# A change to a kernel

A Trainium2 kernel in raw Bass. Each change is traced through the code before it is run; then its result is given, and at the end why.

## The inputs

From the reference program:

~~~python
D_MODEL = 1024
BATCH = 1
SEQ = 256
DEPTH = 2
MLA_HEADS = 8
MLA_NOPE = 64
MLA_ROPE = 32
MLA_V = 64
Q_LORA = 384
KV_LORA = 256
ROPE_BASE = 10000.0
DSA_HEADS = 8
DSA_DIM = 64
IDX_HEADS = 8
IDX_DIM = 32
TOPK_MAX = 256
D_MIX = MLA_HEADS * MLA_V + DSA_HEADS * DSA_DIM
N_EXPERTS = 16
N_GROUPS = 4
EXPERTS_PER_GROUP = N_EXPERTS // N_GROUPS
TOP_K_EXPERTS = 2
GROUP_SCORE_K = 2
D_FF_EXPERT = 512
ALPHA = (2.0 * DEPTH) ** 0.25
BETA = (8.0 * DEPTH) ** -0.25
Q_BLOCK = 128
LN_EPS = 1e-5
RMS_EPS = 1e-6
SPLIT_SIZES = (Q_LORA, KV_LORA, MLA_ROPE, DSA_HEADS * DSA_DIM, DSA_DIM, DSA_DIM,
               IDX_HEADS * IDX_DIM, IDX_DIM, IDX_HEADS)
SPLIT_POINTS = tuple(int(v) for v in np.cumsum(SPLIT_SIZES)[:-1])
IN_COLS = int(sum(SPLIT_SIZES))
DSA_V_START = int(sum(SPLIT_SIZES[:5]))
CTX_LEN = 256
GRID_W = 64
N_EVEN = (DEPTH + 1) // 2
N_ODD = DEPTH // 2
DEEPNORM_ALPHA = (2.0 * DEPTH) ** 0.25
DEEPNORM_BETA = (8.0 * DEPTH) ** -0.25
N_MOD = 9
D_FF = 2816
def setup_inputs(seed=0):
    out = dict(first_inputs(seed))
    for name, value in second_inputs(seed + 1).items():
        if name != "x":
            out[name + "_2"] = value
    return out
def setup_inputs(seed=0):
    import zlib
    import numpy as np
    out = dict(_drawn_inputs(seed))
    spreads = {}
    factors = {'q_norm_g': 8.0,
     'kv_norm_g': 8.0,
     'router_bias': 4.081,
     'ctx_2': 7.544,
     'c_ctx_2': 3.819,
     'ada_b_2': 6.797,
     'gdn_a_log_2': 8.0,
     'gdn_dt_bias_2': 3.738,
     'gdn_out_norm_2': 33.965,
     'cf_dw_bias_2': 8.0,
     'cf_ln_g_2': 34.213,
     'cf_ln_b_2': 32.575,
     'attn_q_norm_2': 24.559,
     'attn_k_norm_2': 29.685}
    for name, (base, spread) in spreads.items():
        noise = np.random.default_rng([zlib.crc32(name.encode()), seed]).standard_normal(out[name].shape)
        drawn = base * np.exp(spread * noise) if base else spread * noise
        out[name] = __import__('jax').numpy.asarray(drawn.astype(out[name].dtype))
    for name, factor in factors.items():
        out[name] = (out[name] * factor).astype(out[name].dtype)
    return out
~~~

## The kernel

This version passes the check below. Parts that the changes do not touch are left out, as marked.

~~~python
from contextlib import ExitStack
import numpy as np
import concourse.bass as bass
from concourse import mybir
F32 = mybir.dt.float32
F32R = mybir.dt.float32r
ALU = mybir.AluOpType
ACT = mybir.ActivationFunctionType
AXX = mybir.AxisListType.X
P = 128
D = 1024
DC = D // P
# ... lines 13 to 26 left out
GH, GD = 4, 128
GCONV, CCONV = 5, 31
CCH = 4
AH, AKV, AD = 8, 2, 128
# ... lines 31 to 38 left out
UNIT = 2048
# ... lines 40 to 52 left out
MOD_GROUP = 4
# ... lines 54 to 78 left out
class Stage:
    def __init__(self, name, base, marks):
        self.name, self.base, self.u0, self.split_units = name, dict(base), None, None
# ... lines 82 to 86 left out
    def unit(self, i):
        return self.u0 + (i if self.split_units is None else self.split_units[i])
    def v(self, eng, name):
        return self.base[eng] + (name if isinstance(name, int) else self.names[eng][name])
    def one(self, eng, name):
        self.seen[eng] += 1
        assert self.names[eng][name] == self.seen[eng], (self.name, eng, name, self.seen[eng])
        return 1
# ... lines 95 to 109 left out
def build(nc, w, out):
    with ExitStack() as ctx:
# ... lines 112 to 145 left out
        HM = sb("HM", [P, DC, N2])
        AREA = 24000
        area = sb("area", [P, AREA])
        ps = ctx.enter_context(nc.psum_tensor("ps", [P, 8, 512], F32))
        pe_done, act_done, dve_done = sem("pe_done"), sem("act_done"), sem("dve_done")
# ... lines 151 to 213 left out
        RT = HM[:, :, T:N2]
        OT1 = HM[:, :, 0:T]
# ... lines 216 to 222 left out
        Zr, AB, Gg, Bb = s.take(4, 512), s.take(4, 16), s.take(4, 8), s.take(4, 8)
# ... lines 224 to 232 left out
        big = [Y[:].rearrange("p a b -> p (a b)"), HM[:].rearrange("p a b -> p (a b)")]
# ... lines 234 to 249 left out
        OT2 = HM[:, :, 0:T]
        now = {"pe": 0, "act": 0, "dve": 0}
        stages, streams, unit_count = {}, [], [0]
        def stage(name, **marks):
            st = Stage(name, now, marks)
            for k in now:
                now[k] += st.total[k]
            stages[name] = st
            return st
        def stream(st, tensor, n, first, step, width=UNIT, split=False):
            if st.u0 is None:
                st.u0 = unit_count[0]
            if not split:
                first += st.base["pe"]
            for c in range(n):
                streams.append((lambda picked, c=c: tensor[c], width, lo_done if split else pe_done, first + c * step))
            unit_count[0] += n
        def out_stage(name, tensor):
            stream(stage(name, pe=DC), tensor, DC // 2, 2, 2)
            count["b"] += DC
        def split_out_stage(name, tensor):
            st = stage(name)
            st.h0, st.x0, st.b0 = count["h"], count["x"], count["b"]
            stream(st, tensor, DC // 2, st.h0 + 2, 2, split=True)
            for c in "hxb":
                count[c] += DC
        def ln_stage(name, logits=False):
            st = stage(name, pe=["parts", "mean", "squares", "var"] + ["logits"] * logits,
                       act=[*[f"sq{k}" for k in range(DC)], "squares", "inverse"] + [f"affine{k}" for k in range(DC * logits)],
# ... lines 279 to 298 left out
        def moe_stage(name, l):
            st = stage(name)
            st.layer, st.u0 = l, unit_count[0]
# ... lines 302 to 310 left out
            order_at[st.u0] = st
            st.split_units = [i for i, u in enumerate(MOE_UNITS) if u[1] < 3]
            st.unit_at = {u: st.u0 + i for i, u in enumerate(MOE_UNITS)}
# ... lines 314 to 321 left out
        def ffn_stage(name, segments, wu, wd, n, modulated=None):
            st = stage(name)
# ... lines 324 to 329 left out
            for m in segments:
                for tensor, n in ((wu[c:c + m], m), (wd[c // 2:(c + m) // 2], m // 2)):
                    stream(st, tensor, n, h + 2, 2, split=True)
# ... lines 333 to 335 left out
        L2_ORDER = [*range(GH, 2 * GH), *range(GH)]
# ... lines 337 to 365 left out
                            both(dve, f"inp{i + 1}")
                        if j == 4:
                            both(pe, f"GC{i + 1}")
                        if j == 5:
                            both(dve, f"dec{i + 1}")
                both(pe, f"V{i}")
                if i < 3:
                    both(pe, f"KK{i + 1}")
                    both(act, f"exp{i + 1}")
                both(act, f"vn{i}")
                both(pe, f"O{i}")
                for d in range(2):
                    act += [f"o{i}.{d}"] * (i % 2 == 0) + [f"eg{i + 1}.{d}"] * (i < 3)
            return dict(pe=pe, act=act, dve=dve)
        sites, site_banks, mod_unit_at, sessions = {}, {}, [], []
        def modulation_site(key, n, banks, first_in=None):
            if first_in:
                sessions.append(first_in)
            q0 = len(mod_unit_at)
            sites[key], site_banks[key] = (q0, n, len(sessions)), banks
            assert n % MOD_GROUP == 0, key
            for q in range(q0, q0 + n):
                mod_unit_at.append(unit_count[0])
                streams.append((lambda picked, q=q: w["ada"][q], UNIT, mod_product, q + 1))
                unit_count[0] += 1
        for l in range(DEPTH):
            n = f"b1.{l}."
            st = stage(n + "in", pe=[f"c{c}" for c in range(14)] + ["rows"], act=[f"c{c}" for c in range(14)] + ["rows"])
            stream(st, w["w_in"][l], 7, 2, 2)
            stream(st, w["w_in_rows"][l], 1, 15, 1, DC * 72)
            stage(n + "rms", pe=["I0", "sums"], act=["sq", "inverse", "R0"])
            modulation_site(n + "rms", 4, (2, 3), n + "rms")
            st = stage(n + "up", pe=[f"c{c}" for c in range(10)] + ["rows"], act=[f"c{c}" for c in range(10)] + ["rows"])
            stream(st, w["w_q_up"][l], 2, 3, 3, 3 * QC * P)
            stream(st, w["w_ukv"][l], 1, 11, 1)
            stage(n + "rope", pe=["I1", "swapped"], act=["R1"])
            modulation_site(n + "rope", 4, (2, 3))
            stage(n + "attend", pe=PE_ORDER1, act=ACT_ORDER1, dve=[x for x in DVE_ORDER1 if x[0] not in "habc"])
            for u, m in MOD_IN_ATTEND.items():
                modulation_site(n + u, m, (6, 7))
            out_stage(n + "out", w["w_o"][l])
            ln_stage(n + "ln1", True)
            modulation_site(n + "ln1", 4, (4, 5))
            st = stage(n + "router", pe=["logits", "turn0", "turn1", "counts", "sides", *[f"got{k}" for k in range(DC)]],
                       act=["exp", "turn0", "turn1", "sides", *[f"got{k}" for k in range(DC)]],
                       dve=["groups", "rest0", "order", "select", "rest1", "gates4", "gates"])
            st.x0 = count["x"]
            count["x"] += DC
            modulation_site(n + "router", 4, (7, 1))
            moe_stage(n + "moe", l)
            ln_stage(n + "ln2")
            modulation_site(n + "ln2", 4, (4, 5), n + "ln2")
        for l in range(DEPTH):
            n = f"b2.{l}."
            ffn_stage(n + "ffn0", FF_SEGS, w["ff_up"][l, 0], w["ff_down"][l, 0], N2, (0, 1))
            ln_stage(n + "ln0")
            if l == 0:
                modulation_site(n + "ln0", 4, (4, 5), n + "ln0")
# ... lines 424 to 436 stand in the diff
                modulation_site(n + "scan", 4, (1, 5), n + "scan")
                stage(n + "merge", pe=["turned"], act=["sq", "inverse"], dve=["sums", "ready"])
                modulation_site(n + "merge", 4, (4, 5))
            else:
                order = [f"q{c}" for c in range(AH)] + [f"k{c}" for c in range(AKV)] + ["v"]
                st = stage(n + "in", pe=order, act=order)
                stream(st, w["attn_in"], 5, 2, 2)
                stream(st, w["attn_v"], 1, 11, 1)
                stage(n + "rms", pe=["sums"] + [f"spread{b}" for b in range(6)], act=[f"sq{b}" for b in range(6)] + ["inverse"],
                      dve=["spread"])
                stage(n + "rope", pe=["swapped"])
                stage(n + "attend", pe=PE_ORDER2, act=ACT_ORDER2, dve=DVE_ORDER2)
            if l == 0:
                split_out_stage(n + "out", w["even_out"])
            else:
                out_stage(n + "out", w["attn_out"])
            ln_stage(n + "ln1")
            if l == 0:
                modulation_site(n + "ln1", 4, (4, 5), n + "ln1")
            ffn_stage(n + "ffn1", FF_SEGS, w["ff_up"][l, 1], w["ff_down"][l, 1], N2 if l < DEPTH - 1 else T, (6, 7))
            ln_stage(n + "ln2")
        assert len(mod_unit_at) == DEPTH * MOD_UNITS, len(mod_unit_at)
        def enter(eng, name):
            st = stages[name]
            if st.base["pe"]:
                eng.wait_ge(pe_done, st.base["pe"])
                eng.wait_ge(act_done, st.base["act"])
                eng.wait_ge(dve_done, st.base["dve"])
            return st
        def fl(ap):
            return ap.rearrange("p h k -> p (h k)")
        def fill_ring(sp):
            picked = None
            for u, (source, width, done, value) in enumerate(streams):
                if u in order_at:
                    n = f"b1.{order_at[u].layer}.router"
                    enter(sp, n)
                    sp.dma_start(SLOTS_, w["slots"]).then_inc(slots_in, 16)
                    sp.wait_ge(dve_done, stages[n].v("dve", "order"))
                    picked = [sp.value_load(group_ids[0:1, 0:1], min_val=0, max_val=GROUPS - 1)]
                if u - FIRST_UNITS in order_at:
                    picked += [sp.value_load(group_ids[0:1, k:k + 1], min_val=0, max_val=GROUPS - 1) for k in range(1, GROUPS)]
                if u >= SLOTS:
                    sp.wait_ge(*streams[u - SLOTS][2:])
                sp.dma_start(ring[:, u % SLOTS, 0:width], source(picked)).then_inc(arrived[u % SLOTS], 16)
        def unit_here(pe, u, i=None):
            value = 16 * (u // SLOTS + 1)
            pe.wait_ge(arrived[u % SLOTS], value if i is None else value + 16 * i)
            return ring[:, u % SLOTS, :]
        def dot(pe, dst, pairs, count=None):
            for n, (a, b) in enumerate(pairs):
                ins = pe.matmul(dst, a, b, start=(n == 0), stop=(n == (count or len(pairs)) - 1))
            return ins
        def three(pe, dst, hi, lo, xh, xl, start, stop):
            pe.matmul(dst, hi, xh, start=start, stop=False, skip_group_check=True)
            pe.matmul(dst, hi, xl, start=False, stop=False, skip_group_check=True)
            return pe.matmul(dst, lo, xh, start=False, stop=stop, skip_group_check=True)
        def split_hi(act, st, j, i):
# ... lines 495 to 501 left out
            act.activation(w_hi[:, j % HALVES, :], ring[:, u % SLOTS, (j % 2) * D:(j % 2 + 1) * D], ACT.Copy)\
# ... lines 503 to 582 left out
        def ffn_act(act, name, l, n, src, xh):
# ... lines 584 to 597 left out
            for k in range(DC if name not in FED else 0):
# ... lines 599 to 604 left out
                act.activation(xh[:, k, 0:n], src[:, k, 0:n], ACT.Copy).then_inc(xhi_done, 1)
# ... lines 606 to 705 left out
        def out_pe(pe, name, src, n):
# ... lines 707 to 709 left out
            for d in range(DC):
                wt = unit_here(pe, st.u0 + d // 2)
                o = (d % 2) * D
                dot(pe, ps[:, d, 0:n], [(wt[:, o + k * P:o + (k + 1) * P], src(k)) for k in range(DC)]).then_inc(pe_done, 1)
# ... lines 714 to 747 left out
        def ln_pe(pe, name, n):
# ... lines 749 to 760 left out
            pe.matmul(ps[:, 2, 0:n], mean_of, row[:, 0, 0:n], start=True, stop=True).then_inc(pe_done, st.one("pe", "mean"))
# ... lines 762 to 764 left out
            for k in range(DC):
                pe.wait_ge(act_done, st.v("act", f"sq{k}"))
# ... lines 767 to 769 left out
            pe.matmul(ps[:, 3, 0:n], mean_of, row[:, 1, 0:n], start=True, stop=True).then_inc(pe_done, st.one("pe", "var"))
# ... lines 771 to 785 left out
        def ln_act(act, link, name, n, g, b, follows=None):
            st = enter(act, name)
            split_first(act, split_hi, follows)
            for k in range(DC):
                act.wait_ge(dve_done, st.v("dve", f"centred{k}"))
                act.activation(SQ[:, k, 0:n], Y[:, k, 0:n], ACT.Square).then_inc(act_done, st.one("act", f"sq{k}"))
            act.wait_ge(pe_done, st.v("pe", "squares"))
            act.activation(row[:, 1, 0:n], ps[:, 1, 0:n], ACT.Copy).then_inc(act_done, st.one("act", "squares"))
            act.wait_ge(pe_done, st.v("pe", "var"))
            power(act, link, row[:, 0, 0:n], row[:, 1, 0:n], ps[:, 3, 0:n], 1.0, col("ln_eps")).then_inc(act_done, st.one("act", "inverse"))
# ... lines 796 to 807 left out
        def ln_dve(dve, link, name, n, follows=None):
# ... lines 809 to 811 left out
            dve.wait_ge(pe_done, st.v("pe", "mean"))
# ... lines 813 to 819 left out
            dve.wait_ge(act_done, st.v("act", "inverse"))
# ... lines 821 to 841 left out
        def folded_act(act, name, n):
            st = stages[name]
            at, feeds = FOLDED[name][0], FOLDED[name][4]
            V_ = VM if feeds else HM
            for k in range(DC):
                act.wait_ge(dve_done, st.v("dve", f"scaled{k}"))
                for part, c in halves_of(n):
                    to = x_hi[:, k, c] if feeds else HM[:, k, c]
                    ins = act.activation(to, V_[:, k, c], ACT.Identity, bias=FOLD[:, at, 1, k, part:part + 1])
                ins.then_inc(xhi_done if feeds else hm_done, 1)
        def folded_dve(dve, name, n):
            st = stages[name]
            at, feeds = FOLDED[name][0], FOLDED[name][4]
            V_ = VM if feeds else HM
# ... lines 856 to 882 left out
        def attend_pe(pe, name, order, scores, mix, block_of, S, PT, RB):
# ... lines 884 to 888 left out
            for step in order:
# ... lines 890 to 916 left out
        def attend_act(act, name, order, heads, S, PT, RB):
            st = enter(act, name)
            flat = ps[:].rearrange("p a b -> p (a b)")
            for step in order:
# ... lines 921 to 929 left out
                elif kind == "P":
                    act.wait_ge(pe_done, st.v("pe", f"T{u}"))
                    ins = act.activation(fl(PT[u % 2]), flat[:, 2048:4096], ACT.Copy)
                else:
                    act.wait_ge(pe_done, st.v("pe", f"B{u}"))
                    ins = act.activation(fl(RB[:, u % 2, :, :]), ps[:, 5, :], ACT.Copy)
# ... lines 936 to 939 left out
        def attend_dve(dve, link, name, order, S, heads, scales, masks, RB, mx, inverse, spread_, outs):
# ... lines 941 to 943 left out
            for step in order:
# ... lines 945 to 947 left out
                elif kind in "ab":
# ... lines 949 to 962 left out
                elif kind == "N":
                    dve.wait_ge(act_done, st.v("act", f"E{u}"))
                    link(dve.reciprocal(inverse, total(u, 0, heads)))
                    out_, in_ = spread_(RB[:, u % 2, :, :], inverse)
# ... lines 967 to 972 left out
        def in1_pe(pe, n):
            st = enter(pe, n)
            for c in range(14):
                wt = unit_here(pe, st.u0 + c // 2)
# ... lines 977 to 979 left out
                dot(pe, ps[:, c % 8, 0:T], [(wt[:, o + k * P:o + (k + 1) * P], X[:, k, 0:T]) for k in range(DC)])\
                    .then_inc(pe_done, st.one("pe", f"c{c}"))
            wt = unit_here(pe, st.u0 + 7)
            pe.wait_ge(act_done, st.v("act", "c7"))
            for t in range(TT):
                ins = dot(pe, ps[:, 6 + t, 0:72], [(X[:, k, t * P:(t + 1) * P], wt[:, k * 72:(k + 1) * 72]) for k in range(DC)])
            ins.then_inc(pe_done, st.one("pe", "rows"))
            pe.drain().then_inc(pe_done, 1)
        def copy_marked(act, st, bank, pairs, mark):
            act.wait_ge(pe_done, st.v("pe", mark))
            for dst, src in pairs:
                ins = act.activation(dst, src, ACT.Copy)
            ins.then_inc(act_done, st.one("act", mark))
        def in1_act(act, n):
# ... lines 994 to 996 left out
            for c, dst in enumerate(plain):
                copy_marked(act, st, c % 8, [(dst, ps[:, c % 8, 0:T])], f"c{c}")
            act.wait_ge(pe_done, st.v("pe", "rows"))
            for t in range(TT):
                act.activation(IW[:, t, :], ps[:, 6 + t, 0:H], ACT.Copy, scale=H ** -0.5)
                ins = act.activation(DV[:, t, :], ps[:, 6 + t, H:H + VD], ACT.Copy)
            ins.then_inc(act_done, st.one("act", "rows"))
            act.drain().then_inc(act_done, 1)
        def rms1_pe(pe, n):
            st = enter(pe, n)
            index_scores(pe, 0).then_inc(pe_done, st.one("pe", "I0"))
            pe.wait_ge(act_done, st.v("act", "sq"))
            dot(pe, ps[:, 0, 0:T], [(mean_of, HM[:, k, 0:T]) for k in range(QC)])
            dot(pe, ps[:, 1, 0:T], [(mean_of, HM[:, QC + k, 0:T]) for k in range(KVC)]).then_inc(pe_done, st.one("pe", "sums"))
            modulation(pe, n, site_banks[n])
            pe.drain().then_inc(pe_done, 1)
        def rms1_act(act, link, n):
            st = enter(act, n)
            act.activation(HM[:, 0:QC, 0:T], QA, ACT.Square)
            act.activation(HM[:, QC:QC + KVC, 0:T], KVA, ACT.Square).then_inc(act_done, st.one("act", "sq"))
            act.wait_ge(pe_done, st.v("pe", "sums"))
            act.activation(row[:, 1, 0:T], ps[:, 0, 0:T], ACT.Ln, scale=float(D) / Q_LORA, bias=col("rms_eps"))
            link(act.activation(row[:, 1, T:N2], ps[:, 1, 0:T], ACT.Ln, scale=float(D) / KV_LORA, bias=col("rms_eps")))
            act.activation(row[:, 0, :], row[:, 1, :], ACT.Exp, scale=-0.5).then_inc(act_done, st.one("act", "inverse"))
# ... lines 1021 to 1023 left out
        def rms1_dve(dve, link, n, l):
            st = enter(dve, n)
            dve.wait_ge(act_done, st.v("act", "inverse"))
# ... lines 1027 to 1031 left out
        def up1_pe(pe, n):
            st = enter(pe, n)
            modulation_kept(pe, n[:-2] + "rms")
            for c in range(6):
                wt = unit_here(pe, st.u0 + c // 3)
                o = (c % 3) * QC * P
                dot(pe, ps[:, c, 0:T], [(wt[:, o + k * P:o + (k + 1) * P], QA[:, k, :]) for k in range(QC)])\
                    .then_inc(pe_done, st.one("pe", f"c{c}"))
            wt = unit_here(pe, st.u0 + 2)
            for c in range(6, 10):
# ... lines 1042 to 1044 left out
                dot(pe, ps[:, c % 8, 0:T], [(wt[:, o + k * P:o + (k + 1) * P], KVA[:, k, :]) for k in range(KVC)])\
                    .then_inc(pe_done, st.one("pe", f"c{c}"))
            pe.wait_ge(act_done, st.v("act", "c3"))
            for t in range(TT):
                ins = dot(pe, ps[:, 2 + t, :], [(KVA[:, k, t * P:(t + 1) * P], wt[:, 1024 + k * 512:1024 + (k + 1) * 512])
# ... lines 1050 to 1052 left out
        def up1_act(act, n):
            st = enter(act, n)
            for c in range(6):
                copy_marked(act, st, c, [(QN[:, c, :] if c < 4 else QR[:, c - 4, :], ps[:, c, 0:T])], f"c{c}")
            for c in range(4):
                copy_marked(act, st, (c + 6) % 8, [(KN[:, c, :], ps[:, (c + 6) % 8, 0:T])], f"c{c + 6}")
            act.wait_ge(pe_done, st.v("pe", "rows"))
            ins = act.activation(V, ps[:, 2:2 + TT, :], ACT.Copy)
# ... lines 1061 to 1075 left out
        def rope1_dve(dve, link, n):
# ... lines 1077 to 1080 left out
            link(dve.tensor_tensor(HM[:, 0:3, 0:T], ps[:, 0:2, :].rearrange("p a (b t) -> p (a b) t", b=2)[:, 0:3, :], outer(con("sin32"), 3), ALU.mult))
            dve.tensor_tensor(QR, QR, HM[:, 0:2, 0:T], ALU.add)
            dve.tensor_tensor(KR, KR, HM[:, 2, 0:T], ALU.add)
# ... lines 1084 to 1104 left out
        def tile(t):
            return slice(t * P, (t + 1) * P)
# ... lines 1107 to 1140 left out
        def spread1(out_, inverse):
            return (out_.rearrange("p b (e d) -> p b e d", e=2),
                    inverse.rearrange("p (e b) -> p b e", e=2).unsqueeze(3).broadcast_to([P, 4, 2, VD]))
        def got_bank(k):
            return k if k < 6 else k - 4
        def router_pe(pe, n):
# ... lines 1147 to 1159 left out
            dot(pe, ps[:, 6, 0:4], [(ones, ing[0]), (ones, ing[1])])
            dot(pe, ps[:, 6, 4:8], [(con("tri0"), ing[0])])
            dot(pe, ps[:, 6, 8:12], [(ones, ing[0]), (con("tri0"), ing[1])]).then_inc(pe_done, st.one("pe", "counts"))
# ... lines 1163 to 1173 left out
            for k in range(DC):
# ... lines 1175 to 1178 left out
                dot(pe, ps[:, got_bank(k), 0:SLOT_N], [(x_[:, t, k * P:(k + 1) * P], S_r[:, t, 0:SLOT_N]) for x_ in (XT_hi, XT_lo) for t in range(TT)])\
                    .then_inc(pe_done, st.one("pe", f"got{k}"))
            pe.drain().then_inc(pe_done, 1)
        def router_act(act, n, follows):
            st = enter(act, n)
            act.activation(row[0:E_N, 0, 0:T], ps[0:E_N, 6, 0:T], ACT.Exp, scale=-1.0).then_inc(act_done, st.one("act", "exp"))
            for k in range(DC):
                act.activation(m_hi[:, k, :], X[:, k, 0:T], ACT.Copy).then_inc(xhi_done, 1)
            for t in range(TT):
                act.wait_ge(pe_done, st.v("pe", f"turn{t}"))
                act.activation(XT_hi[:, t, :].rearrange("p (a b) -> p a b", a=2), ps[:, 2 + 2 * t:4 + 2 * t, :], ACT.Copy)\
                   .then_inc(act_done, st.one("act", f"turn{t}"))
            copy, g = lambda out_, in_: act.activation(out_, in_, ACT.Copy), sites[n][0] // MOD_GROUP
            modulation_rows(act, copy, site_banks[n], g)
            act.wait_ge(pe_done, st.v("pe", "sides"))
            for r, m in enumerate(SIDE_ROWS):
                ins = act.activation(ST_[0:m, r, :], ps[0:m, 7 - r // 2, (r + 1) % 2 * T:((r + 1) % 2 + 1) * T], ACT.Copy)
# ... lines 1196 to 1198 left out
            for k in range(DC):
                act.wait_ge(pe_done, st.v("pe", f"got{k}"))
                act.activation(XG[:, k, :], ps[:, got_bank(k), 0:SLOT_N], ACT.Copy).then_inc(act_done, st.one("act", f"got{k}"))
# ... lines 1202 to 1204 left out
        def router_dve(dve, link, n, l, follows):
# ... lines 1206 to 1244 left out
            sq = lambda i: M4[:, i, :].rearrange("p (a b) -> p a b", a=4)
# ... lines 1246 to 1248 left out
            link(dve.tensor_tensor(sq(1), outer(key, 4), inner(key, 4), ALU.is_gt))
            link(dve.tensor_reduce(place, sq(1), AXX, ALU.add))
            link(dve.tensor_tensor(sq(2), outer(place, 4), inner(con("count4"), 4), ALU.is_equal))
            dve.tensor_tensor(sq(4), sq(2).rearrange("p k g -> p g k"), outer(con("rank_base"), 4), ALU.mult)
            link(dve.tensor_tensor(sq(3), sq(2), outer(con("count4"), 4), ALU.mult))
            link(dve.tensor_reduce(pick_, sq(3), AXX, ALU.add))
            dve.tensor_copy(group_ids[:], pick_).then_inc(dve_done, st.one("dve", "order"))
# ... lines 1256 to 1258 left out
            link(dve.tensor_reduce(base, sq(4), AXX, ALU.add))
# ... lines 1260 to 1289 left out
        def moe_pe(pe, n):
# ... lines 1291 to 1319 left out
            def gates():
# ... lines 1321 to 1326 left out
                for r, (a, m) in enumerate(zip(RANK_AT, SIDE_ROWS)):
                    ins = dot(pe, ps[0:m, 6, 4 * r:4 * r + 4], [(S_[:, t, a:a + m], M4[:, 7, 4 * t:4 * t + 4]) for t in range(TT)])
                ins.then_inc(gates_up, 1)
            def up_third(i):
                if i:
                    pe.wait_ge(third_copied, st.layer * PAIRS + i)
                for hh, kind in enumerate("AB"):
                    wt = unit_here(pe, st.unit_at[kind, 3, i])
                    for q in range(4):
                        k = 4 * hh + q
                        for e in range(2):
                            at = q * N2 + e * T
                            ins = pe.matmul(ps[64 * e:64 * e + 64, 2, 0:T], XG[:, k, SPLIT_SLOTS:SLOT_N], wt[:, at:at + T],
# ... lines 1340 to 1346 left out
            def down_third(i):
                pe.wait_ge(third_copied, st.layer * PAIRS + i + 1)
                wt = unit_here(pe, st.unit_at["D", 3, i])
                for f in range(2):
                    for e in range(2):
                        ins = pe.matmul(ps[64 * e:64 * e + 64, 3, :], HT3[:, i % 2, f, :], wt[:, f * D + e * 512:f * D + (e + 1) * 512],
# ... lines 1353 to 1431 left out
        def moe_act(act, n):
# ... lines 1433 to 1441 left out
            def third_copy(i):
# ... lines 1443 to 1445 left out
                act.activation(HT3[:, i % 2, :, :].rearrange("p a b -> p (a b)"), ps[:, 2, T:T + P], ACT.Copy).then_inc(third_copied, 1)
            for i in range(PAIRS):
# ... lines 1448 to 1456 left out
                if i == 0:
                    act.wait_ge(gates_up, st.layer + 1)
                    act.activation(gate_b[:].rearrange("p (a b) t -> p a (b t)", a=2), ps[:, 4:6, :], ACT.Copy)
                    act.activation(GS, ps[:, 6, 0:12].rearrange("p (a b) -> p a b", b=4), ACT.Copy).then_inc(gates_in, 1)
# ... lines 1461 to 1463 left out
                if i == 0:
                    act.activation(xg_hi[:], XG[:, :, 0:SPLIT_SLOTS], ACT.Copy).then_inc(slots_hi, 1)
# ... lines 1466 to 1469 left out
            act.activation(YR[:, 2, 0:512], ps[:, 3, :], ACT.Copy).then_inc(back_act, 1)
# ... lines 1471 to 1473 left out
            def rows_out(r):
                act.wait_ge(half_used, st.h0 + HALF_AT["D", 1 + r, PAIRS - 1] + 2)
                m = RANK_SLOTS[r]
                act.activation(YR[0:m, r, 0:512], ps[0:m, 2, :], ACT.Copy).then_inc(back_act, 1)
            def copied(i):
                m = RANK_SLOTS[i // PAIRS]
                act.wait_ge(small_turned, st.s0 + i + 1)
                act.activation(e_hi[:, 2 * (i % 2):2 * (i % 2) + 2, 0:m], ps[:, i % 2, 0:T].rearrange("p (a b) -> p a b", a=2)[:, :, 0:m], ACT.Copy)\
# ... lines 1482 to 1579 left out
        def modulation_product(pe, banks, g):
            if g:
                pe.wait_ge(mod_copied, g)
            for r in range(MOD_GROUP):
                wt = unit_here(pe, mod_unit_at[g * MOD_GROUP + r])
                for t in range(4):
                    h, j = divmod(t, 2)
                    ins = pe.matmul(ps[32 * t:32 * t + 32, banks[0], :], cond32[:, 4 * h + r, :], wt[:, t * 512:(t + 1) * 512],
# ... lines 1588 to 1595 left out
            ins.then_inc(mod_turned, 1)
        def modulation_kept(pe, key):
            q0, n, session = sites[key]
            pe.wait_ge(mod_kept, (q0 + n) // MOD_GROUP)
        def modulation_copies(eng, copy, key):
            q0, n, session = sites[key]
            banks = site_banks[key]
            for g in range(q0 // MOD_GROUP, (q0 + n) // MOD_GROUP):
                modulation_rows(eng, copy, banks, g)
                modulation_keep(eng, copy, banks, g)
        def modulation_rows(eng, copy, banks, g):
            eng.wait_ge(mod_product, (g + 1) * MOD_GROUP)
            if g:
                eng.wait_ge(mod_turned, g)
            copy(mod_rows, ps[:, banks[0], :]).then_inc(mod_copied, 1)
        def modulation_keep(eng, copy, banks, g):
            eng.wait_ge(mod_turned, g + 1)
            if g:
                eng.wait_ge(mod_added, g)
            turned = ps[:, banks[1], :].rearrange("p (b h j x) -> p h j b x", b=4, h=2, j=2)
            copy(mod_flat[:, 8 * g:8 * g + 8, :].rearrange("p (j b) e -> p j b e", j=2), turned[:, 0, :, :, 0:2])
            copy(mod_half, turned[:, 1, :, :, 0:2]).then_inc(mod_kept, 1)
        def act_copies(act, key):
            modulation_copies(act, lambda out_, in_: act.activation(out_, in_, ACT.Copy), key)
        def modulation_pool(pool):
            started = 0
            pool.wait_ge(act_step, 1)
            for key, (q0, n, session) in sites.items():
                if session > started:
                    started = session
                    enter(pool, sessions[session - 1])
                    pool.tensor_copy(cond32.rearrange("p k (a b) -> p k a b", b=2), condT[:].unsqueeze(2).broadcast_to([P, DC, 16, 2]))\
                        .then_inc(mod_cond, 1)
                for g in range(q0 // MOD_GROUP, (q0 + n) // MOD_GROUP):
                    pool.wait_ge(mod_kept, g + 1)
                    raw = mod_flat[:, 8 * g:8 * g + 8, :]
                    pool.tensor_tensor(raw, raw, small_part[:].rearrange("p (c e) -> p c e", e=2), ALU.add).then_inc(mod_added, 1)
                    pool.wait_ge(mod_added, g + 1)
                    l, c0 = divmod(8 * g, N_MOD * DC)
                    a = COLS[f"adab{l}"][0] + c0
                    pool.tensor_tensor(raw, raw, inner(cols[:, a:a + 8], 2), ALU.add)
                    if c0 + 8 == N_MOD * DC:
                        pool.drain()
                        for m in (1, 4, 7):
                            pool.tensor_scalar(MD[:, l, m, :, :], MD[:, l, m, :, :], 1.0, None, ALU.add)
                        for m in (2, 8):
                            pool.tensor_scalar(MD[:, l, m, :, :], MD[:, l, m, :, :], 0.5, None, ALU.mult)
                        pool.drain().then_inc(mod_ready, 1)
        def in2_pe(pe, n):
            st = stages[n]
            def chunk(c, k):
                if c == 0:
                    pe.wait_ge(hm_done, k + 1)
                return HM[:, k, :]
            def z_unit(u):
                wt = unit_here(pe, st.u0 + 11 + u)
                for t in range(4):
# ... lines 1653 to 1659 stand in the diff
                    modulation_kept(pe, n[:-2] + "ln0")
                if c >= 8:
                    pe.wait_ge(act_done, st.v("act", f"c{c - 8}"))
# ... lines 1663 to 1673 stand in the diff
            z_unit(0).then_inc(pe_done, st.one("pe", "z0"))
            for c in range(2 * GH):
                pe.wait_ge(act_done, st.v("act", f"sq{c}"))
                i, j = divmod(c, 4)
                ins = pe.matmul(ps[32 * j:32 * j + 32, 7, :], con("pick32", 32 * i, 32), Y[:, c, :], start=i == 0, stop=i == 1,
                                tile_position=(0, 32 * j), skip_group_check=True)
            ins.then_inc(pe_done, st.one("pe", "sums"))
            pe.wait_ge(act_done, st.v("act", "sq"))
            dot(pe, ps[:, 6, :], [(mean_of, VAL[:, c, :]) for c in range(CCH)]).then_inc(pe_done, st.one("pe", "var"))
            z_unit(1).then_inc(pe_done, st.one("pe", "z"))
            pe.wait_ge(act_done, st.v("act", "ab"))
            pe.wait_ge(act_done, st.v("act", "inverse"))
            for at, c in enumerate(L2_ORDER):
                i, j = divmod(c, 4)
                if at >= 4:
                    pe.wait_ge(dve_done, st.v("dve", f"l2.{L2_ORDER[at - 4]}"))
                pe.matmul(ps[:, 4 + at % 4, :], sel_c[32 * j:32 * j + 32, i, :], row[32 * j:32 * j + 32, 0, :], start=True, stop=True,
                          tile_position=(32 * j, 0)).then_inc(pe_done, st.one("pe", f"spread{c}"))
            pe.drain().then_inc(pe_done, 1)
        def seqs(ap):
            return ap.rearrange("p (s t) -> p s t", s=2)
        def in2_act(act, link, n):
            st = enter(act, n)
            for i in range(CCH):
                c = 2 * i
                copy_marked(act, st, c, [(VAL[:, i, :], ps[:, c, :])], f"c{c}")
                act.wait_ge(pe_done, st.v("pe", f"c{c + 1}"))
                if i > 1:
                    act.wait_ge(dve_done, st.v("dve", f"g{i - 2}"))
# ... lines 1703 to 1709 stand in the diff
                act.wait_ge(act_done, st.v("act", f"silu{c}"))
# ... lines 1711 to 1716 stand in the diff
            act.wait_ge(pe_done, st.v("pe", "var"))
            power(act, link, tmp[:, 0, :], tmp[:, 1, :], ps[:, 6, :], float(D) / (CCH * P), col("ln_eps"))\
                .then_inc(act_done, st.one("act", "inverse"))
            tables_silu(act)
            for c in range(2 * GH, 12):
                act.wait_ge(dve_done, st.v("dve", f"conv{c}"))
                act.activation(QKV[:, c, :], QKV[:, c, :], ACT.Silu)
            act.wait_ge(pe_done, st.v("pe", "z"))
            act.activation(Zr, ps[:, 0:4, :], ACT.Silu).then_inc(act_done, st.one("act", "z"))
            act.drain().then_inc(act_done, 1)
        def in2_dve(dve, link, n):
            st = enter(dve, n)
            hc, hl = GCONV // 2, CCONV // 2
            dve.memset(CI[:, :, :, 0:hc].rearrange("p a b c -> p (a b) c"), 0.0)
            dve.memset(CI[:, :, :, hc + T:].rearrange("p a b c -> p (a b) c"), 0.0)
            dve.memset(GL[:, :, :, 0:hl].rearrange("p a b c -> p (a b) c"), 0.0)
            dve.memset(GL[:, :, :, hl + T:].rearrange("p a b c -> p (a b) c"), 0.0)
            dve.tensor_copy(sel_c, inner(con("sel32"), P))
            def glu(i):
                dve.wait_ge(act_done, st.v("act", f"c{1 + 2 * i}"))
                dve.tensor_tensor(GL[:, i, :, hl:hl + T], seqs(VAL[:, i, :]), seqs(SGt[:, i % 2, :]), ALU.mult)\
                   .then_inc(dve_done, st.one("dve", f"g{i}"))
            glu(0)
            for c in range(CCH):
                if c < CCH - 1:
                    glu(c + 1)
                dve.wait_ge(dve_done, st.v("dve", f"g{c}"))
                o = seqs(CF[:, c, :])
                link(dve.tensor_scalar(o, GL[:, c, :, 0:T], col("cconv", c * CCONV), col("cbias", c), ALU.mult, ALU.add))
                for k in range(1, CCONV):
                    ins = dve.scalar_tensor_tensor(o, GL[:, c, :, k:k + T], col("cconv", c * CCONV + k), o, ALU.mult, ALU.add)
                    if k < CCONV - 1 or c < CCH - 1:
                        link(ins)
            ins.then_inc(dve_done, st.one("dve", "cf"))
            for c in range(12):
                if c == 2 * GH:
                    dve.wait_ge(pe_done, st.v("pe", "mean"))
                    dve.scalar_tensor_tensor(CF, outer(ps[:, 5, :], CCH), -float(D) / (CCH * P), CF, ALU.mult, ALU.add)\
                       .then_inc(dve_done, st.one("dve", "centred"))
                o = seqs(QKV[:, c, :])
                dve.wait_ge(act_done, st.v("act", f"c{c + 8}"))
                link(dve.tensor_scalar(o, CI[:, c, :, 0:T], col("gconv", c * GCONV), None, ALU.mult))
                for k in range(1, GCONV):
                    ins = dve.scalar_tensor_tensor(o, CI[:, c, :, k:k + T], col("gconv", c * GCONV + k), o, ALU.mult, ALU.add)
                    if k < GCONV - 1:
                        link(ins)
                ins.then_inc(dve_done, st.one("dve", f"conv{c}"))
            for c in L2_ORDER:
                dve.wait_ge(pe_done, st.v("pe", f"spread{c}"))
                if c < GH:
                    ins = dve.scalar_tensor_tensor(QKV[:, c, :], QKV[:, c, :], GD ** -0.5, ps[:, 4 + c % 4, :], ALU.mult, ALU.mult)
                else:
                    ins = dve.tensor_tensor(QKV[:, c, :], QKV[:, c, :], ps[:, 4 + c % 4, :], ALU.mult)
                ins.then_inc(dve_done, st.one("dve", f"l2.{c}"))
            dve.drain().then_inc(dve_done, 1)
        def pick(c, n):
            return con("pick", 11 - c, n)
        spread_c = Y[:, 0:3, :].rearrange("p a b -> p (a b)").rearrange("p (c q) -> p c q", q=P)
        def rows_pe(pe, n):
# ... lines 1776 to 1789 left out
            ins.then_inc(pe_done, st.one("pe", "sums"))
            pe.drain().then_inc(pe_done, 1)
        def rows_act(act, link, n):
            st = enter(act, n)
            act.activation(gp[:, 0, 32:40], col("alog", 0, 8), ACT.Exp)
            act.activation(AB[:, :, 8:16], AB[:, :, 8:16], ACT.Exp, scale=-1.0)
            act.wait_ge(dve_done, st.v("dve", "dt"))
            act.activation(gp[:, :, 16:24], gp[:, :, 8:16], ACT.Exp).then_inc(act_done, st.one("act", "exp"))
            for t in range(4):
                for i, kind in enumerate("kv"):
                    act.wait_ge(pe_done, st.v("pe", f"{kind}{t}"))
                    dst = (rowK, rowV)[i]
                    act.activation(dst[:, t, :, :].rearrange("p a b -> p (a b)"), ps[:, 2 * t + i, :], ACT.Copy)\
                       .then_inc(act_done, st.one("act", f"{kind}{t}"))
            act.wait_ge(dve_done, st.v("dve", "sums"))
            act.activation(grown_flat, decays_flat, ACT.Exp).then_inc(act_done, st.one("act", "sums"))
            act.drain().then_inc(act_done, 1)
        def rows_dve(dve, link, n):
            st = enter(dve, n)
            x, neg, e, m = [gp[:, :, 8 * i:8 * i + 8] for i in range(4)]
            link(dve.tensor_tensor(x, AB[:, :, 0:8], outer(col("dtb", 0, 8), 4), ALU.add))
# ... lines 1811 to 1822 left out
            link(dve.tensor_scalar(AB[:, :, 8:16], AB[:, :, 8:16], 1.0, None, ALU.add))
            dve.reciprocal(Bb, AB[:, :, 8:16])
# ... lines 1825 to 1827 left out
            dve.wait_ge(pe_done, st.v("pe", "sums"))
            link(dve.tensor_copy(decays_flat[:, 0:64], ps[:, 0, 0:64]))
            dve.tensor_tensor(decays_flat[:, 64:96], decays_flat[:, 32:64], decays_flat[:, 0:32], ALU.subtract)\
               .then_inc(dve_done, st.one("dve", "sums"))
            dve.tensor_tensor(CF, CF, outer(tmp[:, 0, :], CCH), ALU.mult)
            dve.wait_ge(act_done, st.v("act", "sums"))
# ... lines 1834 to 1837 left out
        def scan_pe(pe, n):
            st = enter(pe, n)
            g = sites[n][0] // MOD_GROUP
            def four(bank, left, right, mark):
                for h in range(GH):
                    ins = pe.matmul(ps[:, bank, HEADS[h]], left(h), right(h), start=True, stop=True)
                ins.then_inc(pe_done, st.one("pe", mark))
# ... lines 1845 to 1908 left out
        def scan_act(act, link, n):
            st = enter(act, n)
            g = sites[n][0] // MOD_GROUP
            copy = lambda out_, in_: act.activation(out_, in_, ACT.Copy)
# ... lines 1913 to 1927 left out
            for i in range(4):
                if i == 0:
                    modulation_keep(act, copy, site_banks[n], g)
                for j in range(1, LEVELS):
# ... lines 1932 to 1934 left out
                    for d in range(2 if j == 1 else 0):
# ... lines 1936 to 1938 left out
                        for h in range(GH):
                            ins = act.activation(DN[d]["Ks"][:, h, :], rowK[:, t, h, :], ACT.Copy, scale=grown[:, 2, d, t, h:h + 1])
# ... lines 1941 to 1943 left out
                for d in range(2):
                    t = ORDER[d][i]
                    act.wait_ge(pe_done, st.v("pe", f"V{i}.{d}"))
                    for h in range(GH):
                        ins = act.activation(DN[d]["vn"][:, h, :], ps[:, 4 * d + 3, HEADS[h]], ACT.Copy,
# ... lines 1949 to 2043 left out
        def merge_act(act, link, n):
            st = enter(act, n)
            flat = OR.rearrange("p a b c -> p (a b c)")
            act.activation(Yf[:, 0:2048], flat, ACT.Square).then_inc(act_done, st.one("act", "sq"))
            act.wait_ge(dve_done, st.v("dve", "sums"))
            power(act, link, small2[:, 0:16], small2[:, 16:32], small2[:, 0:16], 1.0 / GD, col("rms_eps"))\
                .then_inc(act_done, st.one("act", "inverse"))
            act_copies(act, n)
            for k in range(GH, DC):
                act.activation(x_hi[:, k, :], CF[:, k - GH, :], ACT.Copy).then_inc(xhi_done, 1)
# ... lines 2054 to 2056 left out
            for k in range(GH):
                act.activation(x_hi[:, k, :], ps[:, k, :], ACT.Copy).then_inc(xhi_done, 1)
            split_first(act, split_hi, follows, 2)
            act.drain().then_inc(act_done, 1)
        def merge_dve(dve, link, n):
            st = enter(dve, n)
            o3 = OR.rearrange("p a b c -> p (a b) c")
            dve.wait_ge(act_done, st.v("act", "sq"))
            dve.tensor_reduce(small2[:, 0:16], Yf[:, 0:2048].rearrange("p (a c) -> p a c", c=P), AXX, ALU.add)\
               .then_inc(dve_done, st.one("dve", "sums"))
            dve.wait_ge(act_done, st.v("act", "inverse"))
# ... lines 2068 to 2088 left out
        def in3_pe(pe, n):
            st = stages[n]
            def chunk(c, k):
                if c == 0:
                    pe.wait_ge(hm_done, DC + k + 1)
                return HM[:, k, :]
            for c in range(AH + AKV):
                wt = unit_here(pe, st.u0 + c // 2)
# ... lines 2097 to 2100 left out
                dot(pe, ps[:, c % 8, 0:m], ((wt[:, o + k * P:o + (k + 1) * P], chunk(c, k)[:, 0:m]) for k in range(DC)), DC)\
                    .then_inc(pe_done, st.one("pe", name))
            wt = unit_here(pe, st.u0 + 5)
            pe.wait_ge(act_done, st.v("act", "q5"))
            for t in range(4):
                ins = dot(pe, ps[:, 2 + t, 0:AKV * AD], [(HM[:, k, tile(t)], wt[:, k * 256:(k + 1) * 256]) for k in range(DC)])
            ins.then_inc(pe_done, st.one("pe", "v"))
            pe.drain().then_inc(pe_done, 1)
        def in3_act(act, n):
            st = enter(act, n)
            for c in range(AH):
                copy_marked(act, st, c, [(AQ[:, c, :], ps[:, c, 0:T])], f"q{c}")
            for c in range(AKV):
                copy_marked(act, st, c, [(AK[:, c, :], ps[:, c, :])], f"k{c}")
            copy_marked(act, st, 2, [(AV, ps[:, 2:6, 0:AKV * AD])], "v")
# ... lines 2116 to 2120 left out
        def rms3_pe(pe, n):
            st = enter(pe, n)
            for c in range(HEADS3):
                if c % 2 == 0:
                    pe.wait_ge(act_done, st.v("act", f"sq{c // 2}"))
                ins = pe.matmul(ps[0:HEADS3, 0, 0:T], pick(c, HEADS3), squares3[:, c, :], start=(c == 0), stop=(c == HEADS3 - 1))
            ins.then_inc(pe_done, st.one("pe", "sums"))
            pe.wait_ge(dve_done, st.v("dve", "spread"))
            pe.wait_ge(act_done, st.v("act", "inverse"))
            for c in range(HEADS3):
                ins = pe.matmul(ps[:, c // 2, (c % 2) * T:(c % 2 + 1) * T], spread_c[0:HEADS3, c, :], row[0:HEADS3, 0, 0:T],
                                start=True, stop=True)
                if c % 2:
                    ins.then_inc(pe_done, st.one("pe", f"spread{c // 2}"))
            pe.drain().then_inc(pe_done, 1)
        def rms3_act(act, link, n):
            st = enter(act, n)
            for b in range(6):
                act.activation(squares3[:, 2 * b:2 * b + 2, :], heads3[:, 2 * b:2 * b + 2, :], ACT.Square)\
                   .then_inc(act_done, st.one("act", f"sq{b}"))
            act.wait_ge(pe_done, st.v("pe", "sums"))
            power(act, link, row[0:HEADS3, 0, 0:T], row[0:HEADS3, 1, 0:T], ps[0:HEADS3, 0, 0:T], 1.0 / AD, col("rms_eps")[0:HEADS3])\
                .then_inc(act_done, st.one("act", "inverse"))
            act.drain().then_inc(act_done, 1)
        def rms3_dve(dve, link, n):
            st = enter(dve, n)
            dve.tensor_copy(spread_c, inner(con("ident", 0, 12), P)).then_inc(dve_done, st.one("dve", "spread"))
            for b in range(6):
                dve.wait_ge(pe_done, st.v("pe", f"spread{b}"))
# ... lines 2150 to 2176 left out
        def mix2(pe, u, PT):
            g_ = u % AKV
            for h in range(4):
                ins = dot(pe, ps[:, 4, h * P:(h + 1) * P], [(AV[:, s_, g_ * AD:(g_ + 1) * AD], PT[:, h * 4 + s_, :]) for s_ in range(4)])
            return ins
        def spread2(out_, inverse):
            return out_, inner(inverse, P)
# ... lines 2184 to 2368 left out
def chunks_of(wt):
    k, n = wt.shape[0] // P, wt.shape[1] // P
    return wt.reshape(k, P, n, P).transpose(2, 1, 0, 3).reshape(n, P, k * P)
def rows_of(wt):
    k, n = wt.shape[0] // P, wt.shape[1]
    return wt.reshape(k, P, n).transpose(1, 0, 2).reshape(P, k * n)
# ... lines 2375 to 2379 left out
def spread(v):
    return np.broadcast_to(v.reshape(1, -1), (P, v.size))
def lay_out(a):
# ... lines 2383 to 2396 left out
        both = np.stack([a[k][l].reshape(E_N, 2, HALVES, P, 2, T) for k in ("w_gate", "w_up")])
        mu.append(both.transpose(2, 1, 5, 4, 3, 0, 6).reshape(2, 2 * E_N, P, UNIT))
        md.append(grouped(a["w_down"][l].reshape(MOE_CH, P, D), 2))
    w.update(w_in=np.stack(w_in), w_in_rows=np.stack(rows_), w_q_up=np.stack(qup), w_ukv=np.stack(ukv), w_o=np.stack(wo),
             moe_up=np.stack(mu), moe_down=np.stack(md))
    both = np.concatenate(list(a["ada_w_2"]), axis=1).reshape(2, MOD_GROUP, P, DEPTH * MOD_UNITS // MOD_GROUP, 2, 512)
# ... lines 2403 to 2407 left out
    qkv, z, ab, val, gate = np.split(a["even_w_in_2"][0], [3 * GH * GD, 4 * GH * GD, 4 * GH * GD + 4 * GH,
# ... lines 2409 to 2411 left out
    w["even_ab"] = rows_of(ab)[None]
    w["even_z"] = np.stack([rows_of(z[0:D // 2]), rows_of(z[D // 2:])])
# ... lines 2414 to 2431 left out
    c["rbias"], c["alog"], c["dtb"] = spread(a["router_bias"]), spread(a["gdn_a_log_2"][0]), spread(a["gdn_dt_bias_2"][0])
    c["outn"], c["rw"] = spread(a["gdn_out_norm_2"][0]), rows_of(a["router_w"])
# ... lines 2434 to 2454 left out
~~~

## The check

Each version is built for the chip and then run in the instruction-level simulator with its race detector on. The run must end, and the outputs must be finite and agree with the reference within bounds. A version can fail by a data race, a semaphore race, a deadlock, NaN or inf, wrong values, a read of memory that it has not written, or a refusal by the build. The simulator fills memory that was never written with NaN and refuses most reads of bytes that still belong to an earlier tile. The race detector takes semaphore waits and drains, with what follows from them, as order. Queue order serves between TensorE's matmuls and transposes, except in the row-tile case below; on another engine it does not order a compute instruction's write after an earlier compute instruction's read, whatever the distance. It also counts as data races, when nothing orders them, two engines on one PSUM bank and 32-partition quadrant, reads included; two matmuls from different row tiles of one tiling mode into one bank and quadrant; and two Pool instructions in which different Q7 cores both read or both write the same 16 partitions, the cores being counted from each operand's start partition. A wait on an engine's compute instruction covers its earlier compute instructions. Most reads of SBUF or PSUM bytes last written under another tensor's name are refused, padding included.

## Change 1, to the kernel above

~~~diff
--- before.py
+++ after.py
@@ -424,13 +424,13 @@
             stage(n + "mod1")
             if l == 0:
                 order = [f"c{c}" for c in range(20)]
-                st = stage(n + "in", pe=order + ["ab", "mean", "z0", "sums", "var", "z"] + [f"spread{c}" for c in L2_ORDER],
-                           act=order + ["ab"] + [x for c in range(2 * GH) for x in (f"silu{c}", f"sq{c}")] + ["sq", "l2", "inverse", "z"],
+                st = stage(n + "in", pe=order + ["mean", "z0", "sums", "var", "z"] + [f"spread{c}" for c in L2_ORDER],
+                           act=order + [x for c in range(2 * GH) for x in (f"silu{c}", f"sq{c}")] + ["sq", "ab", "l2", "inverse", "z"],
                            dve=["g0", "g1", "g2", "g3", "cf"] + [f"conv{c}" for c in range(8)] + ["centred"]
                            + [f"conv{c}" for c in range(8, 12)] + [f"l2.{c}" for c in L2_ORDER])
                 stream(st, w["even_in"], 10, 2, 2)
-                stream(st, w["even_ab"], 1, 21, 1, DC * 16)
-                stream(st, w["even_z"], 2, 23, 3)
+                stream(st, w["even_ab"], 1, 22, 1, DC * 16)
+                stream(st, w["even_z"], 2, 22, 3)
                 stage(n + "rows", pe=["k0", "v0", "k1", "v1", "k2", "v2", "k3", "v3", "sums"],
                       act=["exp", "k0", "v0", "k1", "v1", "k2", "v2", "k3", "v3", "sums"], dve=["dt", "gate", "sums"])
                 stage(n + "scan", **scan_marks())
@@ -1653,7 +1653,11 @@
                     for k in range(4):
                         ins = pe.matmul(ps[:, t, :], HM[:, 4 * u + k, tile(t)], wt[:, k * 512:(k + 1) * 512],
                                         start=(u == 0 and k == 0), stop=(u == 1 and k == 3))
-                return ins
+                        if u == 0:
+                            for e in range(2 * k, 2 * k + 2):
+                                mark = pe.matmul(ps[:, 4, t * 16:t * 16 + 16], HM[:, e, tile(t)], wt_ab[:, e * 16:e * 16 + 16],
+                                                 start=e == 0, stop=e == DC - 1)
+                return ins if u else mark
             for c in range(20):
                 wt = unit_here(pe, st.u0 + c // 2)
                 if c == 4:
@@ -1663,11 +1667,7 @@
                 o = (c % 2) * D
                 dot(pe, ps[:, c % 8, :], ((wt[:, o + k * P:o + (k + 1) * P], chunk(c, k)) for k in range(DC)), DC)\
                     .then_inc(pe_done, st.one("pe", f"c{c}"))
-            wt = unit_here(pe, st.u0 + 10)
-            pe.wait_ge(act_done, st.v("act", "c15"))
-            for t in range(4):
-                ins = dot(pe, ps[:, 4, t * 16:t * 16 + 16], [(HM[:, k, tile(t)], wt[:, k * 16:k * 16 + 16]) for k in range(DC)])
-            ins.then_inc(pe_done, st.one("pe", "ab"))
+            wt_ab = unit_here(pe, st.u0 + 10)
             pe.wait_ge(dve_done, st.v("dve", "cf"))
             dot(pe, ps[:, 5, :], [(mean_of, CF[:, c, :]) for c in range(CCH)]).then_inc(pe_done, st.one("pe", "mean"))
             pe.wait_ge(act_done, st.v("act", "c19"))
@@ -1703,7 +1703,6 @@
                 act.activation(SGt[:, i % 2, :], ps[:, c + 1, :], ACT.Sigmoid).then_inc(act_done, st.one("act", f"c{c + 1}"))
             for c in range(12):
                 copy_marked(act, st, c % 8, [(CI[:, c, :, 2:2 + T], seqs(ps[:, c % 8, :]))], f"c{c + 8}")
-            copy_marked(act, st, 4, [(AB.rearrange("p a b -> p (a b)"), ps[:, 4, 0:64])], "ab")
             for c in range(2 * GH):
                 act.wait_ge(dve_done, st.v("dve", f"conv{c}"))
                 act.activation(QKV[:, c, :], QKV[:, c, :], ACT.Silu).then_inc(act_done, st.one("act", f"silu{c}"))
@@ -1711,6 +1710,8 @@
                 act.activation(Y[:, c, :], QKV[:, c, :], ACT.Square).then_inc(act_done, st.one("act", f"sq{c}"))
             act.wait_ge(dve_done, st.v("dve", "centred"))
             act.activation(VAL, CF, ACT.Square).then_inc(act_done, st.one("act", "sq"))
+            act.wait_ge(pe_done, st.v("pe", "z0"))
+            act.activation(AB.rearrange("p a b -> p (a b)"), ps[:, 4, 0:64], ACT.Copy).then_inc(act_done, st.one("act", "ab"))
             tables_log_exp(act)
             act.wait_ge(pe_done, st.v("pe", "sums"))
             power(act, link, row[:, 0, :], row[:, 1, :], ps[:, 7, :], 1.0, col("rms_eps")).then_inc(act_done, st.one("act", "l2"))
~~~

### Trace

1. Hunks in order.
- Mark lists: "ab" leaves the PE list. In the ACT list it moves from after c19 to after "sq".
- Streams: `even_ab` release value 21 becomes 22. `even_z` first value 23 becomes 22, step 3.
- `z_unit`: for u == 0, ab matmuls into bank 4 are interleaved with z matmuls into banks 0 to 3. The function returns `mark`.
- PE body: the standalone ab product goes, with its wait on ACT c15. `wt_ab = unit_here(...)` remains.
- ACT: the `copy_marked` for ab on bank 4 goes.
- ACT: a wait on PE z0 and a copy from bank 4 to AB are added after "sq".

2. Mark counts. PE: c0..c19 are 1 to 20, mean 21, z0 22, sums 23, var 24, z 25. The spreads follow, issued in L2_ORDER as listed. ACT: c0..c19 are 1 to 20, silu/sq pairs 21 to 36, sq 37, ab 38, l2 39, inverse 40, z 41. The body issues "sq", then "ab", then "l2", so the printed `one` calls agree with the list.

3. Ring release. The ab unit is last read inside `z_unit(0)`, whose end is z0 = 22. The first z unit is also last read there, and the second ends at 25 = 22 + 3. Is the ab unit refilled too early? The increment rides on `mark`, the e = 7 ab matmul of t = 3. It is issued after the last z matmul of k = 3, and the Trainium skill's TensorE page says matmuls complete in program order. Both units are therefore finished at 22.

4. Indices in `z_unit(0)`. For t = 0, k = 0 the z matmul has start True into bank 0, then e = 0, 1. The middle trip k = 2 gives e = 4, 5, and k = 3 gives e = 6, 7 with stop at 7. `HM[:, e, tile(t)]` covers all eight chunks; `wt_ab[:, e * 16:e * 16 + 16]` reaches column 128 = DC * 16. All products are made once. `wt_ab` is assigned in the enclosing function before `z_unit(0)` is called, so the closure finds it.

5. Do the interleaved groups spoil each other? The z group for t is in bank t, and the ab groups are in bank 4. The ab group of t = 0 closes before t = 1 starts its own at columns 16..31. A start clears bits over bank 4 but not data, as the skill's PSUM page says, and finished columns are not added to again. The z groups of u = 0 stay open until u = 1, in banks 0 to 3, which no ab matmul touches. The sums go to bank 7 and var to bank 6. The values are intact.

6. Bank 4 readers. c12 was put in bank 4 and copied by ACT under c12. `z_unit(0)` follows `pe.wait_ge(act_done, st.v("act", "c19"))`, which covers that copy. Afterwards bank 4 is next written by the first spread, behind waits for "ab" and "inverse". That closes the new ab copy. Banks 0 to 3 held c16..c19, and the same c19 wait covers them.

7. Deadlock question. ACT now waits for z0 after "sq". PE reaches z0 after cf, mean and ACT c19. DVE cf needs g0..g3, which need only ACT c1, c3, c5, c7. ACT "sq" needs centred, which needs mean, issued by PE before z0. PE "sums" waits for ACT sq0..sq7, all earlier than ab in ACT order. No cycle shows in the printed lines.

8. Removed waits. The deleted block carried `pe.wait_ge(act_done, st.v("act", "c15"))`. It guarded bank 4, but it stood ahead of everything PE did later. The next writer is now:
`dot(pe, ps[:, 5, :], [(mean_of, CF[:, c, :]) ...])`
preceded only by `unit_here` and `pe.wait_ge(dve_done, st.v("dve", "cf"))`. Who last used bank 5? c = 13, since 13 % 8 = 5. ACT reads it in `copy_marked(act, st, c % 8, [(CI[:, c, :, ...], seqs(ps[:, c % 8, :]))], "c13")` with loop index 5. So does anything order that ACT read before the mean's write?

9. PE loop waits: from c = 8, wait for ACT c{c-8}. c = 8 waits c0, c = 13 waits c5, and the last trip c = 19 waits c11. The highest ACT value known to PE on leaving the loop is 12 (c11). The c13 copy is value 14.

10. Does cf bring it? `glu(i)` waits for ACT c{1 + 2 * i}, at most c7. The CF convolution reads GL and columns only, linked on DVE itself. The conv loop, which waits for ACT c8 and on, begins after cf. Hence cf implies ACT through c7 and no further. `centred` and every conv mark lie later in DVE order, so they add nothing.

11. Does the ring wait bring it? `unit_here(pe, st.u0 + 10)` waits for a DMA. Its issuer waits for `streams[u - SLOTS]`, whose semaphore is pe_done, lo_done, raw_used or mod_product of earlier units. None of those is a mark of ACT's c12 or c13 copy in this stage. `modulation_kept` at c == 4 comes before c13 exists. The c19 wait stands after the mean's dot, too late.

12. Thus ACT's read of bank 5 for c13 and PE's write of bank 5 for mean have no ordering path. The long CF convolution makes ACT likely to finish first in time, but elapsed time is not an order for the detector. PE in-order completion concerns PE alone. The accesses are on different engines in the same bank and all quadrants.

13. Remaining places. The mean's result is read by DVE under "mean", unchanged. AB is written before ACT's final drain, and its reader is the later rows stage. The copy has a PSUM source and an SBUF destination on ACT, which is legal. Bank 6 (c14) and bank 7 (c15) are written after the c19 wait, so only bank 5 is exposed.

14. Weighing: marks, release values, accumulation and progress all hold. The removed c15 wait was also what put ACT's c13 copy before the mean matmul, and nothing printed replaces it. The forecast is a data race on PSUM bank 5.

Verdict before the run: it fails with a data race (chance of passing: 5 in 100).

### Result

The version failed with a data race.

~~~text
PsumBankConflict: PSUM bank conflict (core 0): PE WRITE(ps) and the earlier Activation READ(ps) both use PSUM bank 5, partitions 0-31, and nothing orders them: the earlier instruction is Activation instruction #887 and engine PE is only synchronized with Activation instructions through #885.
Prior Instruction I-3939 : ACT Activation wait:S[pe_done]>=193 out=[dt.float32@area_set+2602:[[24000, 128], [260, 2], [1, 256]]] in=[dt.float32@ps_set+2560:[[4096, 128], [1, 512]], 0, 1, 0] func=ActivationFunctionType.Copy  update:S[act_done]++1
Current Instruction I-18451 :  PE Matmult wait:S[dve_done]>=151 out=[dt.float32@ps_set+2560:[[4096, 128], [1, 512]]] in=[dt.float32@area_set+19920:[[24000, 128], [1, 512]], dt.float32@cons_set+128:[[4757, 128], [1, 128]]] start_tensor_calc=True stop_tensor_calc=False tile_size=(128, 128) tile_position=(0, 0) 
~~~

## Trying a fix

Step 12 found this fault. Offset 2560 is bank 5. Activation #887 is the c13 copy, and PE's c11 wait reaches only #885; the current Matmult is the mean product, waiting on DVE cf. The repair must put the c13 copy before that product; the c19 wait comes too late.

~~~diff
--- before.py
+++ after.py
@@ -1669,4 +1669,5 @@
                     .then_inc(pe_done, st.one("pe", f"c{c}"))
             wt_ab = unit_here(pe, st.u0 + 10)
+            pe.wait_ge(act_done, st.v("act", "c13"))
             pe.wait_ge(dve_done, st.v("dve", "cf"))
             dot(pe, ps[:, 5, :], [(mean_of, CF[:, c, :]) for c in range(CCH)]).then_inc(pe_done, st.one("pe", "mean"))
~~~

The c13 wait orders ACT's bank 5 read before the mean product's write. It adds no mark and leaves every count alone. ACT reaches c13 after PE's c13 product and the early GLU steps, so no cycle arises. Banks 0 to 4, 6 and 7 are first rewritten behind the c19 wait, and the ab copy is ordered before the spread into bank 4. A fault in left-out lines is the remaining risk. Chance of passing: 93 in 100.

The patched version passed the check.

The patched version passed, which confirms that an order between ACT's c13 copy and the mean product was what the check lacked. It was not run on a chip. The patch cures the fault with the lowest ACT mark that covers the bank 5 reader. It keeps all of the change and gives up only letting the mean product run ahead of that copy. The printed lines show no other place to mend.

## Why change 1 failed

The deciding rule is in the message and in the Trainium skill's PSUM page: two engines on one bank and quadrant must be kept apart. Before the change, the ab block's wait on ACT c15 stood ahead of the mean product and covered the c13 copy as well. On a chip an overlap would raise `PSUM_COLLISION` and can spoil the read, and nothing in the changed kernel guarantees that the copy finishes first.

The trace in hindsight. Steps 8 to 10 decided it, and they hold: the lost c15 wait, the highest ACT mark known to PE on leaving its loop, and "cf" reaching ACT only through c7.

Step 11 rested in part on left-out lines: `SLOTS` and the increments of `lo_done` are not printed. The message settles that doubt, since PE was synchronized only through #885. The patched version, which adds only the c13 wait, also bears out steps 2 to 7 in the simulator: mark counts, ring release, interleaved groups and progress. It agrees with step 13, that only bank 5 was exposed. No second fault showed.

To carry over. When a block that used one PSUM bank is removed or moved, list its semaphore waits and check each later access on that engine: a wait meant for one bank may be the only order after another engine's earlier access to another bank.
